# A change to a kernel

A Trainium2 kernel in Tile. Each change is traced through the code before it is run; then its result is given, and at the end why.

## The inputs

From the reference program:

~~~python
D_MODEL = 2048
BATCH = 1
SEQ = 512
DEPTH = 1
CHUNK = 64
Q_BLOCK = 128
D_SSM = D_MODEL // 2
SSD_HEADDIM = 64
SSD_HEADS = D_SSM // SSD_HEADDIM
SSD_GROUPS = 2
SSD_STATE = 128
SSD_CONV = 4
SSD_CONV_DIM = D_SSM + 2 * SSD_GROUPS * SSD_STATE
MLA_V = 128
MLA_HEADS = (D_MODEL - D_SSM) // MLA_V
MLA_NOPE = 128
MLA_ROPE = 64
MLA_Q_RANK = 512
MLA_KV_RANK = 256
ROPE_THETA = 10000.0
D_IN_PROJ = D_SSM + SSD_CONV_DIM + SSD_HEADS + MLA_Q_RANK + MLA_KV_RANK + MLA_ROPE
D_FF = 5632
FFN_CONV = 3
PLE_DIM = 256
NORM_EPS = 1e-6
kernel_name = "hybrid_ssd_mla_convffn_ple_block"
~~~

The reference program's inputs, by name, type and shape:

~~~text
x: float32 [1, 512, 2048]
p: float32 [1, 1, 512, 256]
positions: int32 [1, 512]
mix_norm_w: float32 [1, 2048]
w_in: float32 [1, 2048, 3408]
conv_w: float32 [1, 4, 1536]
conv_b: float32 [1, 1536]
dt_bias: float32 [1, 16]
a_log: float32 [1, 16]
d_skip: float32 [1, 16]
ssd_norm_w: float32 [1, 1024]
q_a_norm_w: float32 [1, 512]
w_q_b: float32 [1, 512, 1536]
kv_a_norm_w: float32 [1, 256]
w_kv_b: float32 [1, 256, 2048]
w_out: float32 [1, 2048, 2048]
ffn_norm_w: float32 [1, 2048]
w_ffn_up: float32 [1, 2048, 11264]
ffn_conv_w: float32 [1, 3, 11264]
ffn_conv_b: float32 [1, 11264]
w_ffn_down: float32 [1, 5632, 2048]
ple_norm_w: float32 [1, 2048]
w_ple_gate: float32 [1, 2048, 2048]
b_ple_gate: float32 [1, 2048]
w_ple_proj: float32 [1, 256, 2048]
ple_post_norm_w: float32 [1, 2048]
final_norm_w: float32 [2048]
~~~

## The kernel

This version passes the check below. Parts that the changes do not touch are left out, as marked.

~~~python
import math
from contextlib import ExitStack
import concourse.bass as bass
import concourse.tile as tile
from concourse import mybir
from concourse._compat import with_exitstack
F32 = mybir.dt.float32
F32R = mybir.dt.float32r
I32 = mybir.dt.int32
AF = mybir.ActivationFunctionType
ALU = mybir.AluOpType
AX = mybir.AxisListType
P = 128
S = 512
NT = S // P
DM = 2048
KT = DM // P
D_SSM = 1024
NH = 16
HD = 64
CH = 64
NST = 128
QR = 512
KVR = 256
MH = 8
NOPE = 128
ROPE = 64
VD = 128
DFF = 5632
PLE = 256
EPS = 1e-6
SCALE = 1.0 / math.sqrt(NOPE + ROPE)
BIG = 3.0e38
PI = 3.1415925
RND = 12582912.0
INV710 = 0.0014084508238220826
D710 = 6.0288706728107443e-05
INV2PI = 0.15915494309189535
C2A = 6.28125
C2B = 0.0019350051879882812
C2C = 3.019915981956753e-07
_LAYOUT = [
    ("ident", 128), ("mixg", 16), ("ones", 128), ("mhalf", 4),
    ("strict", 128), ("tri", 128), ("minmask", 128), ("freq", 1), ("sgn", 1),
    ("ffng", 16), ("pleg", 16), ("qag", 4), ("kvag", 2), ("ssdg", 8),
    ("convw", 48), ("convb", 12), ("dskip", 8), ("dtb", 1), ("alog", 1),
    ("fcw", 264), ("fcb", 88),
]
_OFF = {}
_o = 0
for _n, _w in _LAYOUT:
    _OFF[_n] = (_o, _w)
    _o += _w
NCONST = _o
NEARLY = 128 + 16 + 128 + 4
@with_exitstack
def block_kernel(ctx, tc, ins, out, dbg=None, stop=None):
    nc = tc.nc
    PS = bass.MemoryType.PSUM
    x, p, positions, consts = ins["x"], ins["p"], ins["positions"], ins["consts"]
    w_in, w_q_b, w_kv_b, w_out = ins["w_in"], ins["w_q_b"], ins["w_kv_b"], ins["w_out"]
    w_up, w_down = ins["w_ffn_up"], ins["w_ffn_down"]
    w_gate, w_proj = ins["w_ple_gate"], ins["w_ple_proj"]
    cpool = ctx.enter_context(tc.tile_pool(name="cpool", bufs=1))
    small = ctx.enter_context(tc.tile_pool(name="small", bufs=1))
    wpool = ctx.enter_context(tc.tile_pool(name="wpool", bufs=1))
    spool = ctx.enter_context(tc.tile_pool(name="spool", bufs=57))
    dpool = ctx.enter_context(tc.tile_pool(name="dpool", bufs=1, space=bass.MemoryType.DRAM))
    psum = ctx.enter_context(tc.tile_pool(name="psum", bufs=8, space=PS))
    cnt = [0]
    def nm(s):
        cnt[0] += 1
        return f"{s}_{cnt[0]}"
    def slot(name, dt=F32):
        return spool.tile([P, 512], dt, tag="s", name=nm(name))
    def bank(name):
        return psum.tile([P, 512], F32, tag="ps", name=nm(name))
    def tiny(name, w=4, bufs=6):
        return small.tile([P, w], F32, tag=f"t{w}_{bufs}", name=nm(name), bufs=bufs)
    def D(name, ap):
        if dbg is not None:
            dbg(nc, name, ap)
    cst = cpool.tile([P, NCONST], F32, name="cst")
    nc.scalar.dma_start(cst[:, :NEARLY], consts[:, :NEARLY])
    def C(name, a=0, b=None):
        o, w = _OFF[name]
        return cst[:, o + a:o + (w if b is None else b)]
    ident = C("ident")
    ones = C("ones")
    onesr = cpool.tile([P, P], F32R, name="onesr")
    nc.vector.tensor_copy(onesr, ones)
    def shaped(t, shape):
        if len(shape) == 2:
            return t[:, :shape[0] * shape[1]].rearrange("p (a b) -> p a b", a=shape[0])
        return t[:, :shape[0]]
    def wload(src, shape):
        raw = wpool.tile([P, 1024], F32, tag="raw", name=nm("raw"), bufs=3)
        v = shaped(raw, shape)
        nc.sync.dma_start(v, src)
        return v
    def wparts(shape):
        hi = wpool.tile([P, 1024], F32R, tag="hi", name=nm("whi"), bufs=3)
        lo = wpool.tile([P, 1024], F32R, tag="lo", name=nm("wlo"), bufs=3)
        return shaped(hi, shape), shaped(lo, shape)
    def wsplit(src, shape):
        raw = wload(src, shape)
        hi, lo = wparts(shape)
        nc.scalar.copy(hi, raw)
        nc.vector.tensor_tensor(lo, raw, hi.bitcast(F32), ALU.subtract)
        return hi, lo
    def wunit(w, k0, nk, c0, ncol):
        return wsplit(w[k0 * P:(k0 + nk) * P, c0:c0 + ncol].rearrange("(k p) c -> p k c", p=P),
                      (nk, ncol))
    class Stream:
        def __init__(self, specs):
            self.specs, self.i = specs, 0
            self.nxt = wunit(*specs[0])
        def get(self):
            cur = self.nxt
            self.i += 1
            self.nxt = wunit(*self.specs[self.i]) if self.i < len(self.specs) else None
            return cur
    def acc3(ps, a, b, first, last):
        nc.tensor.matmul(ps, a[0], b[0], start=first, stop=False)
        nc.tensor.matmul(ps, a[0], b[1], start=False, stop=False)
        nc.tensor.matmul(ps, a[1], b[0], start=False, stop=last)
    def cols(w, k, m):
        return w[0][:, k, m * P:(m + 1) * P], w[1][:, k, m * P:(m + 1) * P]
    def split(src, name, new=None):
        hi = (new or slot)(name + "h", F32R)
        lo = (new or slot)(name + "l", F32R)
        nc.scalar.copy(hi, src)
        nc.vector.tensor_tensor(lo, src, hi.bitcast(F32), ALU.subtract)
        return hi, lo
    def split_gain(src, g, name):
        hi = slot(name + "h", F32R)
        lo = slot(name + "l", F32R)
        nc.scalar.activation(hi, src, AF.Copy, scale=g)
        nc.vector.scalar_tensor_tensor(lo, src, g, hi.bitcast(F32), ALU.mult, ALU.subtract)
        return hi, lo
    class SumSq:
        def __init__(self, name):
            self.name, self.n, self.acc = name, 0, None
        def add(self, src):
            sq = slot(self.name + "sq")
            nc.scalar.activation(sq, src, AF.Square)
            if self.n == 0:
                self.acc = sq
            else:
                nc.gpsimd.tensor_tensor(self.acc, self.acc, sq, ALU.add)
            self.n += 1
        def tok(self, dim):
            ps = bank(self.name + "ss")
            for t in range(NT):
                nc.tensor.matmul(ps[:, t:t + 1], self.acc[:, t * P:(t + 1) * P], ones[:, 0:1],
                                 start=True, stop=True)
            ms = tiny("ms")
            nc.vector.tensor_scalar(ms, ps[:, :NT], 1.0 / dim, EPS, ALU.mult, ALU.add)
            self.rt = tiny("rt")
            nc.gpsimd.tensor_tensor(self.rt, ms, C("mhalf"), ALU.pow)
            return self.rt
        def diag(self):
            hi = small.tile([P, NT], F32R, tag="rth", name=nm("rth"), bufs=2)
            lo = tiny("rtl")
            nc.vector.tensor_copy(hi, self.rt)
            nc.vector.tensor_tensor(lo, self.rt, hi.bitcast(F32), ALU.subtract)
            self.dg = []
            for v in (hi.bitcast(F32), lo):
                d = slot("dg", F32R)
                nc.vector.tensor_tensor(d.rearrange("p (t q) -> p t q", t=NT),
                                        ident.unsqueeze(1).to_broadcast([P, NT, P]),
                                        v.unsqueeze(2).to_broadcast([P, NT, P]), ALU.mult)
                self.dg.append(d)
        def bcast(self):
            pb = bank(self.name + "bc")
            for i in range(2):
                nc.tensor.matmul(pb, onesr, self.dg[i], start=i == 0, stop=i == 1)
            rb = slot(self.name + "rb")
            nc.scalar.copy(rb, pb)
            return rb
    def drive(main, filler):
        debt = 0.0
        for wait in main:
            debt += wait
            while debt > 0.0 and filler is not None:
                d = next(filler, None)
                if d is None:
                    filler = None
                else:
                    debt -= d
    xd = dpool.tile([KT, P, S], F32, name="xd")
    ph1 = ctx.enter_context(ExitStack())
    ext = ph1.enter_context(tc.tile_pool(name="ext1", bufs=1))
    def eslot(name, dt=F32):
        return ext.tile([P, 512], dt, tag="e", name=nm(name), bufs=8)
    xg = []
    n0 = SumSq("n0")
    idle = slot("idle", mybir.dt.bfloat16)
    nc.vector.memset(idle, 0.0)
    nc.scalar.activation(slot("idle")[:, :8], idle[:, :8], AF.Copy, scale=0.0)
    pwarm = bank("warm")
    for _ in range(8):
        nc.tensor.matmul(pwarm, idle[:, :P], idle, start=True, stop=True)
    psA = [bank(f"pa{m}") for m in range(7)]
    wA = []
    xr = [None]
    def prep_x(kt):
        if kt == 0:
            xr[0] = shaped(wpool.tile([P, 1024], F32, tag="raw", name=nm("raw"), bufs=3), (NT, 256))
            for i in range(2):
                nc.sync.dma_start(xr[0][:, :, i * P:(i + 1) * P],
                                  x[:, i * P:(i + 1) * P].rearrange("(t p) f -> p t f", p=P))
        elif kt % 2 == 0:
            xr[0] = wload(x[:, kt * P:(kt + 2) * P].rearrange("(t p) f -> p t f", p=P), (NT, 256))
        pt = bank("xt")
        for t in range(NT):
            nc.tensor.transpose(pt[:, t * P:(t + 1) * P], xr[0][:, t, (kt % 2) * P:(kt % 2 + 1) * P], ident)
        xg.append(split_gain(pt, C("mixg", kt, kt + 1), "xg"))
        xt = slot("xt")
        nc.vector.tensor_copy(xt, pt)
        nc.gpsimd.dma_start(xd[kt], xt)
        n0.add(xt)
    def prep_w(kt):
        raw = wload(w_in[kt * P:(kt + 1) * P, 2560:3408], (848,))
        hi, lo = wparts((848,))
        for a, b, o in (((0, 256, 16), (256, 832, 16)) if kt == 0 else ((0, 832, 16),)) + ((832, 848, -832),):
            nc.scalar.copy(hi[:, a:b], raw[:, a + o:b + o])
            nc.vector.tensor_tensor(lo[:, a:b], raw[:, a + o:b + o], hi[:, a:b].bitcast(F32), ALU.subtract)
        wA.append((hi, lo))
    lead = 3
    nx = nw = 0
    for kt in range(KT):
        while nx < min(KT, kt + 1 + min(lead, kt + 1)):
            prep_x(nx)
            nx += 1
        while nw < min(KT, kt + 2):
            prep_w(nw)
            nw += 1
        if kt == 3:
            nc.sync.dma_start(cst[:, NEARLY:], consts[:, NEARLY:])
        if kt == KT - 1:
            n0.tok(DM)
            n0.diag()
        hi, lo = wA[kt]
        for m in range(7):
            if kt == KT - 1 and m == 5:
                rb0 = n0.bcast()
            c0, c1 = m * P, min(848, (m + 1) * P)
            acc3(psA[m][:c1 - c0], (hi[:, c0:c1], lo[:, c0:c1]), xg[kt], kt == 0, kt == KT - 1)
    order = [4, 5, 0, 1, 2, 3] + [-4, -3, -2, -1]
    st = Stream([(w_in, u * 4, 4, 1024 + g * 256, 256) for g in order for u in range(4)])
    nq, nk = SumSq("nq"), SumSq("nk")
    qa, kva = [], []
    for m in range(6):
        t = slot("qa")
        nc.vector.tensor_tensor(t, psA[m], rb0, ALU.mult)
        (qa if m < 4 else kva).append(t)
        (nq if m < 4 else nk).add(t)
    kd = slot("kd")
    nc.vector.tensor_tensor(kd[:80], psA[6][:80], rb0[:80], ALU.mult)
    D("qa", qa[0])
    D("kd", kd[:80])
    def softplus_dt():
# ... lines 264 to 268 left out
        ax = slot("ax")
        nc.vector.scalar_tensor_tensor(ax[:16], xb[:16], -1.0, xb[:16], ALU.mult, ALU.max)
        ex = slot("ex")
        nc.scalar.activation(ex[:16], ax[:16], AF.Exp, scale=-1.0)
        ea = tiny("ea", 1)
        nc.scalar.activation(ea[:16], C("alog")[:16], AF.Exp)
        den = slot("den")
# ... lines 276 to 283 left out
        nc.vector.scalar_tensor_tensor(pl[:16], pl[:16], 1.0, ex[:16], ALU.add, ALU.mult)
        nc.vector.tensor_scalar(xb[:16], xb[:16], 0.0, None, ALU.max)
        nc.vector.scalar_tensor_tensor(dta[:16], pl[:16], 2.0, xb[:16], ALU.mult, ALU.add)
        nc.vector.tensor_scalar(dta[32:48], dta[:16], ea[:16], -1.0, ALU.mult, ALU.mult)
# ... lines 288 to 290 left out
    xs = ext.tile([P, 8, S], F32, tag="big", name="xs", bufs=1)
# ... lines 292 to 294 left out
    def conv_x(j, ps):
        u = slot("u")
        nc.vector.tensor_tensor(u, ps, rb0, ALU.mult)
        o = slot("cv")
        cw = C("convw", j * 4, j * 4 + 4)
        nc.scalar.activation(o, u, AF.Identity, scale=cw[:, 3:4], bias=C("convb", j, j + 1))
        for d in (1, 2, 3):
            nc.vector.scalar_tensor_tensor(o[:, d:], u[:, :S - d], cw[:, 3 - d:4 - d], o[:, d:],
                                           ALU.mult, ALU.add)
        if j < 8:
            dst = xs[:, j]
        else:
            dst = slot("bc")
            bc[j - 8] = dst
        nc.scalar.activation(dst, o, AF.Silu)
        conv_done.add(j)
    def in_proj_rest():
        for g in order:
            ps = [bank("pd"), bank("pd")]
            for u in range(4):
                w = st.get()
                for m in range(2):
                    for k in range(4):
                        acc3(ps[m], cols(w, k, m), xg[u * 4 + k], u == 0 and k == 0, u == 3 and k == 3)
                if u == 3:
                    for m in range(2):
                        if g >= 0:
                            conv_x(g * 2 + m, ps[m])
                        else:
                            j = (g + 4) * 2 + m
                            zt[j] = slot("z")
                            nc.vector.tensor_tensor(zt[j], ps[m], rb0, ALU.mult)
                yield 5.2
    def rope_tables():
        posi = slot("posi", I32)
        nc.sync.dma_start(posi, positions[0:1, :].to_broadcast([P, S]))
        ang = slot("ang")
        nc.vector.tensor_copy(ang, posi)
        nc.vector.tensor_scalar(ang, ang, C("freq"), None, ALU.mult)
        q1 = slot("q1")
        nc.vector.tensor_scalar(q1, ang, INV710, RND, ALU.mult, ALU.add)
        nc.vector.tensor_scalar(q1, q1, RND, None, ALU.subtract)
        q1h = slot("q1h", F32R)
        nc.vector.tensor_copy(q1h, q1)
        q1l = slot("q1l")
        nc.vector.tensor_tensor(q1l, q1, q1h.bitcast(F32), ALU.subtract)
        nc.vector.scalar_tensor_tensor(ang, q1h.bitcast(F32), -710.0, ang, ALU.mult, ALU.add)
        nc.vector.scalar_tensor_tensor(ang, q1l, -710.0, ang, ALU.mult, ALU.add)
# ... lines 343 to 345 left out
        nc.vector.tensor_scalar(q3, q3, INV2PI, RND, ALU.mult, ALU.add)
        nc.vector.tensor_scalar(q3, q3, RND, None, ALU.subtract)
        for cc in (C2A, C2B, C2C):
            nc.vector.scalar_tensor_tensor(ang, q3, -cc, ang, ALU.mult, ALU.add)
# ... lines 350 to 353 left out
        nc.scalar.activation(cost, ang, AF.Sin, scale=0.5)
# ... lines 355 to 357 left out
        return sint, cost
    def rotate(dst, src, rows, co, si):
        tmp = slot("rt")
        for b0 in range(0, rows, 64):
            nc.vector.tensor_tensor(tmp[b0:b0 + 32], src[b0 + 32:b0 + 64], si[b0 + 32:b0 + 64], ALU.mult)
            nc.vector.tensor_tensor(tmp[b0 + 32:b0 + 64], src[b0:b0 + 32], si[b0:b0 + 32], ALU.mult)
        nc.vector.tensor_tensor(dst[:rows], src[:rows], co[:rows], ALU.mult)
        nc.vector.tensor_tensor(dst[:rows], dst[:rows], tmp[:rows], ALU.add)
    A = {}
# ... lines 367 to 389 left out
    def mla_split():
        A["kg"] = [split_gain(kva[j], C("kvag", j, j + 1), "kg") for j in range(2)]
        yield 0.0
        A["qg"] = [split_gain(qa[j], C("qag", j, j + 1), "qg") for j in range(4)]
        yield 3.0
# ... lines 395 to 400 left out
    dtt = small.tile([P, 4, 64], F32, name="dtt")
    cda = small.tile([P, 8, 16], F32, name="cda")
    dtt = small.tile([P, NT, 64], F32, name="dtt")
    cda = small.tile([P, NT, 16], F32, name="cda")
    adh = small.tile([P, NT, 16], F32R, name="adh")
    adl = small.tile([P, NT, 16], F32, name="adl")
    strictr = cpool.tile([P, P], F32R, name="strictr")
# ... lines 408 to 421 left out
    def h3(t, h=8):
        return t.rearrange("p (h d) -> p h d", h=h)
    def ssd_group(g):
        G = {}
# ... lines 426 to 428 left out
        def seg_a(q):
# ... lines 430 to 451 left out
            bt = v["bt"] = small.tile([P, P], F32, tag="bt", name=nm("bt"), bufs=2)
            nc.scalar.copy(bt, pb[:, :P])
            cbm = v["cbm"] = small.tile([P, P], F32, tag="cbm", name=nm("cbm"), bufs=2)
# ... lines 455 to 555 left out
    for _ in dense:
# ... lines 557 to 577 left out
    def mla_pair(hp):
# ... lines 579 to 635 left out
        def scores(i):
            rr = slice(i * 64, i * 64 + 64)
            for qb in range(NT):
                qs = slice(qb * P, (qb + 1) * P)
                n = (qb + 1) * P
                ps = bank("psc")
                if qb == 0:
                    nc.tensor.matmul(ps[:, :n], qf[i][:, qs], kf[i][:, :n], start=True, stop=False)
                    nc.tensor.matmul(ps[:, :n], qf[2][rr, qs], kr[rr, :n], start=False, stop=True)
                else:
                    acc3(ps[:, :n], (qn[i][0][:, qs], qn[i][1][:, qs]),
                         (kn[i][0][:, :n], kn[i][1][:, :n]), True, False)
                    nc.tensor.matmul(ps[:, :n], qst[i][:, qs], krh[:, :n], start=False, stop=False)
                    nc.tensor.matmul(ps[:, :n], qst[i][rr, qs], krl[rr, :n], start=False, stop=True)
                nc.vector.tensor_tensor(ps[:, qb * P:n], ps[:, qb * P:n], C("minmask"), ALU.min)
                mx = tiny("mx", 1, 8)
                nc.vector.reduce_max(mx, ps[:, :n], AX.X)
                nc.vector.tensor_scalar(mx, mx, -SCALE, None, ALU.mult)
                pr = slot("pr")
                sm = tiny("sm", 1, 8)
                nc.scalar.activation(pr[:, :n], ps[:, :n], AF.Exp, scale=SCALE, bias=mx, accum_out=sm)
                rs = tiny("rs", 1, 8)
                nc.vector.reciprocal(rs, sm)
                nc.vector.tensor_scalar(pr[:, :n], pr[:, :n], rs, None, ALU.mult)
                prob[i, qb] = pr
        pt_parts = {}
        def transposes(i):
            for kb in range(NT):
                pt = bank("pt")
                for qb in range(kb, NT):
                    nc.tensor.transpose(pt[:, qb * P:(qb + 1) * P], prob[i, qb][:, kb * P:(kb + 1) * P], ident)
                cs = slice(kb * P, S)
                if kb < 3:
                    ph, pl = slot("ph", F32R), slot("pl", F32R)
                    nc.scalar.copy(ph[:, cs], pt[:, cs])
                    nc.vector.tensor_tensor(pl[:, cs], pt[:, cs], ph[:, cs].bitcast(F32), ALU.subtract)
                    pt_parts[i, kb] = (ph, pl)
                else:
                    pf = small.tile([P, P], F32, tag="pf", name=nm("pf"), bufs=2)
                    nc.scalar.copy(pf, pt[:, cs])
                    pt_parts[i, kb] = pf
        def values(i):
            pv = bank("po")
            hc = slice(i * P, (i + 1) * P)
            for kb in range(NT):
                cs = slice(kb * P, S)
                pp = pt_parts[i, kb]
                if kb < 3:
                    acc3(pv[:, cs], (vp[kb][0][:, hc], vp[kb][1][:, hc]), (pp[0][:, cs], pp[1][:, cs]),
                         kb == 0, False)
                else:
                    nc.tensor.matmul(pv[:, cs], vp[kb][:, hc], pp, start=False, stop=True)
            j = hp * 2 + i
            if j == 0:
                ym[0] = ext.tile([P, 8, S], F32R, tag="big", name="ymh", bufs=1)
            hi, lo = ym[0][:, j], slot("ymlo", F32R)
            nc.scalar.copy(hi, pv)
            nc.vector.tensor_tensor(lo, pv, hi.bitcast(F32), ALU.subtract)
            y_parts[8 + j] = (hi, lo)
        scores(0)
        yield 5.0
        scores(1)
        yield 2.0
        transposes(0)
        yield 4.0 if hp else 10.0
        values(0)
        transposes(1)
        yield 6.0
        values(1)
    xT = [None] * KT
    def w_out_gen(half, st, done):
        for cu in range(8):
            ps = [bank("pw"), bank("pw")]
            for u in range(2):
                w = st.get()
                for m in range(2):
                    for k in range(4):
                        acc3(ps[m], cols(w, k, m), y_parts[half * 8 + u * 4 + k], u == 0 and k == 0,
                             u == 1 and k == 3)
                if u == 1:
                    for m in range(2):
                        j = cu * 2 + m
                        if xT[j] is None:
                            xT[j] = slot("xT")
                            nc.sync.dma_start(xT[j], xd[j])
                        nc.vector.tensor_tensor(xT[j], ps[m], xT[j], ALU.add)
                        done(j)
                yield 5.2
    def w_out_specs(half):
        return [(w_out, half * 8 + u * 4, 4, cu * 256, 256) for cu in range(8) for u in range(2)]
    pnd = dpool.tile([NT, 4, P, 512], F32, name="pnd")
    prs = small.tile([P, NT], F32, name="prs")
    def proj_gen():
        praw = wload(p.rearrange("(t p) f -> p t f", p=P), (NT, 256))
        pp = []
        for k in range(2):
            pt = bank("ppt")
            for t in range(NT):
                nc.tensor.transpose(pt[:, t * P:(t + 1) * P], praw[:, t, k * P:(k + 1) * P], ident)
            pp.append(split(pt, "pT"))
        yield 1.7
        pss = small.tile([P, NT, 4], F32, name="pss")
        for nb in range(4):
            w = wunit(w_proj, 0, 2, nb * 512, 512)
            for t in range(NT):
                ts = slice(t * P, (t + 1) * P)
                ps = bank("pp")
                for k in range(2):
                    acc3(ps, (pp[k][0][:, ts], pp[k][1][:, ts]), (w[0][:, k], w[1][:, k]), k == 0, k == 1)
                pr = slot("prj")
                nc.scalar.copy(pr, ps)
                nc.gpsimd.dma_start(pnd[t, nb], pr)
                nc.scalar.activation(pr, ps, AF.Square, accum_out=pss[:, t, nb:nb + 1])
            yield 5.2
        ms = tiny("ms")
        nc.vector.reduce_sum(ms, pss, AX.X)
        nc.vector.tensor_scalar(ms, ms, 1.0 / DM, EPS, ALU.mult, ALU.add)
        nc.gpsimd.tensor_tensor(prs, ms, C("mhalf"), ALU.pow)
    def chain(*gens):
        for g in gens:
            yield from g
    def mla():
        for hp in range(4):
            yield from mla_pair(hp)
    main = mla()
    gn = gate_norm(1)
    next(gn)
    next(main)
    next(gn)
    next(main)
    next(gn)
    fill = chain(w_out_gen(0, Stream(w_out_specs(0)), lambda j: None), proj_gen())
    drive(main, fill)
    for _ in fill:
        pass
    n1 = SumSq("n1")
    xg = [None] * KT
    def renorm(j, gname, nsum):
        xg[j] = split_gain(xT[j], C(gname, j, j + 1), "xg")
        nsum.add(xT[j])
    NCK = DFF // 512
    def up_specs(c):
        return [(w_up, u * 4, 4, part * DFF + c * 512 + h * 256, 256)
                for h in range(2) for part in range(2) for u in range(4)]
    def down_specs(c):
        return [(w_down, c * 4, 4, cu * 256, 256) for cu in range(8)]
    specs = w_out_specs(1) + up_specs(0)
    for c in range(NCK):
        specs += (up_specs(c + 1) if c + 1 < NCK else []) + down_specs(c)
    specs += [(w_gate, u * 2, 2, nb * 512, 512) for nb in range(4) for u in range(8)]
    st = Stream(specs)
    for _ in w_out_gen(1, st, lambda j: renorm(j, "ffng", n1)):
        pass
    D("x1", xT[5])
    ph1.close()
    ph2 = ctx.enter_context(ExitStack())
    ext2 = ph2.enter_context(tc.tile_pool(name="ext2", bufs=1))
    def fslot(name, dt=F32):
        return ext2.tile([P, 512], dt, tag="f", name=nm(name), bufs=16)
    rbf = [None]
    def ffn_conv(t, ps):
        u = fslot("u")
        nc.vector.tensor_tensor(u, ps, rbf[0], ALU.mult)
        o = fslot("o")
        cw = C("fcw", t * 3, t * 3 + 3)
        nc.scalar.activation(o, u, AF.Identity, scale=cw[:, 2:3], bias=C("fcb", t, t + 1))
        for d in (1, 2):
            nc.vector.scalar_tensor_tensor(o[:, d:], u[:, :S - d], cw[:, 2 - d:3 - d], o[:, d:],
                                           ALU.mult, ALU.add)
        return o
    def ffn_up(c):
        gp = []
        for h in range(2):
            pss = []
            for part in range(2):
                ps = [bank("pu"), bank("pu")]
                for u in range(4):
                    w = st.get()
                    for m in range(2):
                        for k in range(4):
                            acc3(ps[m], cols(w, k, m), xg[u * 4 + k], u == 0 and k == 0, u == 3 and k == 3)
                    if c == 0 and h == 0 and part == 1:
                        if u == 0:
                            n1.tok(DM)
                            n1.diag()
                        elif u == 1:
                            rbf[0] = n1.bcast()
                pss.append(ps)
            for m in range(2):
                t = c * 4 + h * 2 + m
                a = ffn_conv(t, pss[0][m])
                b = ffn_conv(44 + t, pss[1][m])
                nc.scalar.activation(a, a, AF.Silu)
                nc.vector.tensor_tensor(a, a, b, ALU.mult)
                gp.append(split(a, "g"))
                if t == 0:
                    D("g0", a)
        return gp
    n2 = SumSq("n2")
    def ffn_down(c, gp, last):
        for cu in range(8):
            w = st.get()
            for m in range(2):
                j = cu * 2 + m
                ps = bank("pn")
                for k in range(4):
                    acc3(ps, cols(w, k, m), gp[k], k == 0, k == 3)
                nc.vector.tensor_tensor(xT[j], ps, xT[j], ALU.add)
                if last:
                    renorm(j, "pleg", n2)
    gp = ffn_up(0)
    for c in range(NCK):
        gn = ffn_up(c + 1) if c + 1 < NCK else None
        ffn_down(c, gp, c == NCK - 1)
        gp = gn
    D("x2", xT[5])
    ph2.close()
    ext3 = ctx.enter_context(tc.tile_pool(name="ext3", bufs=1))
    bcs = []
    for name in ("ple_post_norm_w", "b_ple_gate", "final_norm_w"):
        b = ext3.tile([P, DM], F32, name=name)
        nc.sync.dma_start(b, ins[name][0:1, :].to_broadcast([P, DM]))
        bcs.append(b)
    pwb, bgb, fwb = bcs
    fss = small.tile([P, NT, 4], F32, name="fss")
    fms = small.tile([P, NT], F32, name="fms")
    xk, pn = {}, {}
    def x_back(nb, t):
        px = bank("pxt")
        for j in range(4):
            nc.tensor.transpose(px[:, j * P:(j + 1) * P], xT[nb * 4 + j][:, t * P:(t + 1) * P], ident)
        xk[t, nb] = slot("xk")
        nc.scalar.copy(xk[t, nb], px)
    def embed(nb, t):
        cs = slice(nb * 512, (nb + 1) * 512)
        pn[t, nb] = slot("pn")
        nc.sync.dma_start(pn[t, nb], pnd[t, nb])
        nc.vector.scalar_tensor_tensor(pn[t, nb], pn[t, nb], prs[:, t:t + 1], pwb[:, cs], ALU.mult, ALU.mult)
    rt2 = [None]
    gts = {}
    def gate_a(t, nb, ps):
        gt = gts[t, nb] = ext3.tile([P, 512], F32, tag="gt", name=nm("gt"), bufs=4)
        nc.vector.scalar_tensor_tensor(gt, ps, rt2[0][:, t:t + 1], bgb[:, nb * 512:(nb + 1) * 512],
                                       ALU.mult, ALU.add)
        nc.scalar.activation(gt, gt, AF.Sigmoid)
    def gate_b(t, nb):
        cs = slice(nb * 512, (nb + 1) * 512)
        gt, o = gts[t, nb], pn[t, nb]
        nc.vector.tensor_tensor(o, gt, o, ALU.mult)
        nc.vector.tensor_tensor(o, xk[t, nb], o, ALU.add)
        nc.scalar.activation(gt, o, AF.Square, accum_out=fss[:, t, nb:nb + 1])
        if nb < 3:
            nc.gpsimd.tensor_tensor(o, o, fwb[:, cs], ALU.mult)
        if nb == 2:
            nc.vector.reduce_sum(fms[:, t:t + 1], fss[:, t, :3], AX.X)
            nc.vector.tensor_scalar(fms[:, t:t + 1], fms[:, t:t + 1], 1.0 / DM, EPS, ALU.mult, ALU.add)
    frs = {}
    def final_a(t):
        ms = tiny("fm", 1, 4)
        nc.vector.tensor_scalar(ms, fss[:, t, 3:4], 1.0 / DM, fms[:, t:t + 1], ALU.mult, ALU.add)
        frs[t] = tiny("fr", 1, 4)
        nc.gpsimd.tensor_tensor(frs[t], ms, C("mhalf", 0, 1), ALU.pow)
    def final_b(t, nb):
        cs = slice(nb * 512, (nb + 1) * 512)
        o, fr = pn[t, nb], frs[t]
        if nb == 3:
            nc.vector.scalar_tensor_tensor(o, o, fr, fwb[:, cs], ALU.mult, ALU.mult)
        elif nb == 2 and t == NT - 1:
            nc.vector.tensor_scalar(o, o, fr, None, ALU.mult)
        else:
            nc.scalar.activation(o, o, AF.Copy, scale=fr)
        (nc.scalar if nb == 1 and t == NT - 1 else nc.sync).dma_start(out[t * P:(t + 1) * P, cs], o)
    def gate_mm(ps, t, w, kt):
        ts = slice(t * P, (t + 1) * P)
        acc3(ps, (xg[kt][0][:, ts], xg[kt][1][:, ts]), (w[0][:, kt % 2], w[1][:, kt % 2]),
             kt == 0, kt == KT - 1)
    for nb in range(4):
        ps = [bank("pg") for _ in range(NT)]
        late = 3 if nb == 3 else 0
        for u in range(8 - late):
            w = st.get()
            for k in range(2):
                for t in range(NT):
                    gate_mm(ps[t], t, w, u * 2 + k)
            if nb == 0 and u >= 1 and u <= 4:
                for t in range(NT):
                    x_back(u - 1, t)
            if nb == 0 and u == 5:
                rt2[0] = n2.tok(DM)
            if u == 4:
                for t in range(NT):
                    embed(nb, t)
        if late:
            ws = [st.get() for _ in range(late)]
            with tc.manual_schedule():
                for t in range(NT):
                    for i, w in enumerate(ws):
# ... lines 933 to 942 left out
                for i in (2, 0, 1, 3):
                    final_b(NT - 1, i)
        else:
            for t in range(NT):
                gate_a(t, nb, ps[t])
            for t in range(NT):
                gate_b(t, nb)
_INV_FREQ = [
# ... lines 951 to 959 left out
_W = ["w_in", "w_q_b", "w_kv_b", "w_out", "w_ffn_up", "w_ffn_down", "w_ple_gate", "w_ple_proj"]
def _arrays(inputs):
# ... lines 962 to 964 left out
    def cols(v):
        return v.reshape(-1, P).T
    def pad(v):
        o = np.zeros((P, v.shape[1]), f)
        o[:v.shape[0]] = v
        return o
    i, j = np.arange(P)[:, None], np.arange(P)[None, :]
    fr = np.array(_INV_FREQ, f)
    parts = {
        "ident": np.eye(P, dtype=f),
        "ones": np.ones((P, P), f),
        "mhalf": np.full((P, 4), -0.5, f),
        "strict": (i > j).astype(f),
        "tri": (i <= j).astype(f),
        "minmask": np.where((i < CH) & (j >= CH), -BIG, BIG).astype(f),
        "freq": np.tile(fr, 4)[:, None],
        "sgn": np.where((np.arange(P) % 64) < 32, 1.0, -1.0).astype(f)[:, None],
        "mixg": cols(a["mix_norm_w"]), "ffng": cols(a["ffn_norm_w"]), "pleg": cols(a["ple_norm_w"]),
        "qag": cols(a["q_a_norm_w"]), "kvag": cols(a["kv_a_norm_w"]), "ssdg": cols(a["ssd_norm_w"]),
        "convw": a["conv_w"].reshape(4, 12, P).transpose(2, 1, 0).reshape(P, 48),
        "convb": cols(a["conv_b"]),
        "dskip": np.repeat(a["d_skip"].reshape(8, 2), HD, axis=1).T,
        "dtb": pad(a["dt_bias"].reshape(16, 1)), "alog": pad(a["a_log"].reshape(16, 1)),
        "fcw": a["ffn_conv_w"].reshape(3, 88, P).transpose(2, 1, 0).reshape(P, 264),
        "fcb": cols(a["ffn_conv_b"]),
    }
    d = {"consts": np.ascontiguousarray(np.concatenate([parts[n] for n, _ in _LAYOUT], axis=1))}
    d["x"] = a["x"].reshape(S, DM)
    d["p"] = a["p"].reshape(S, PLE)
# ... lines 994 to 1000 left out
def kernel(**inputs):
# ... lines 1002 to 1008 left out
    for name, a in _arrays(inputs).items():
        arrays[f"in_{name}_dram"] = a
        aps[name] = nc.dram_tensor(f"in_{name}_dram", a.shape, _mybir.dt.from_np(a.dtype),
                                   kind="ExternalInput").ap()
    out = nc.dram_tensor("out_0_dram", (S, DM), F32, kind="ExternalOutput").ap()
# ... lines 1014 to 1018 left out
~~~

## The check

Each version is built for the chip and then run in the instruction-level simulator with its race detector on. The run must end, and the outputs must be finite and agree with the reference within bounds. A version can fail by a data race, a semaphore race, a deadlock, NaN or inf, wrong values, a read of memory that it has not written, or a refusal by the build. The simulator fills memory that was never written with NaN and refuses most reads of bytes that still belong to an earlier tile. Tile gives a tile its slot at its first write; tiles of one tag take their slots in the order in which the code first writes them, while other ready work may be reordered; a deadlock over slots is found when the kernel is built. The race detector takes semaphore waits and drains, with what follows from them, as order. Queue order serves between TensorE's matmuls and transposes, except in the row-tile case below; on another engine it does not order a compute instruction's write after an earlier compute instruction's read, whatever the distance. It also counts as data races, when nothing orders them, two engines on one PSUM bank and 32-partition quadrant, reads included; two matmuls from different row tiles of one tiling mode into one bank and quadrant; and two Pool instructions in which different Q7 cores both read or both write the same 16 partitions, the cores being counted from each operand's start partition. A wait on an engine's compute instruction covers its earlier compute instructions. Most reads of SBUF or PSUM bytes last written under another tensor's name are refused, padding included.

## Change 1, to the kernel above

~~~diff
--- before.py
+++ after.py
@@ -6,6 +6,8 @@
 from concourse._compat import with_exitstack
 F32 = mybir.dt.float32
 F32R = mybir.dt.float32r
+F16 = mybir.dt.float16
+BF16 = mybir.dt.bfloat16
 I32 = mybir.dt.int32
 AF = mybir.ActivationFunctionType
 ALU = mybir.AluOpType
@@ -31,6 +33,8 @@
 EPS = 1e-6
 SCALE = 1.0 / math.sqrt(NOPE + ROPE)
 BIG = 3.0e38
+EXPO = 0x7F800000
+XMAX = 45.26
 PI = 3.1415925
 RND = 12582912.0
 INV710 = 0.0014084508238220826
@@ -71,8 +75,8 @@
     def nm(s):
         cnt[0] += 1
         return f"{s}_{cnt[0]}"
-    def slot(name, dt=F32):
-        return spool.tile([P, 512], dt, tag="s", name=nm(name))
+    def slot(name, dt=F32, shape=(512,)):
+        return spool.tile([P, *shape], dt, tag="s", name=nm(name))
     def bank(name):
         return psum.tile([P, 512], F32, tag="ps", name=nm(name))
     def tiny(name, w=4, bufs=6):
@@ -94,13 +98,13 @@
             return t[:, :shape[0] * shape[1]].rearrange("p (a b) -> p a b", a=shape[0])
         return t[:, :shape[0]]
     def wload(src, shape):
-        raw = wpool.tile([P, 1024], F32, tag="raw", name=nm("raw"), bufs=3)
+        raw = wpool.tile([P, 1024], F32, tag="raw", name=nm("raw"), bufs=6)
         v = shaped(raw, shape)
         nc.sync.dma_start(v, src)
         return v
     def wparts(shape):
         hi = wpool.tile([P, 1024], F32R, tag="hi", name=nm("whi"), bufs=3)
-        lo = wpool.tile([P, 1024], F32R, tag="lo", name=nm("wlo"), bufs=3)
+        lo = wpool.tile([P, 1024], F32R, tag="lo", name=nm("wlo"), bufs=2)
         return shaped(hi, shape), shaped(lo, shape)
     def wsplit(src, shape):
         raw = wload(src, shape)
@@ -178,6 +182,32 @@
             rb = slot(self.name + "rb")
             nc.scalar.copy(rb, pb)
             return rb
+    onesb = cpool.tile([P, P], BF16, name="onesb")
+    nc.vector.memset(onesb, 1.0)
+    junk = cpool.tile([P, 1024], BF16, name="junk")
+    def scale_sum(st16):
+        tot = bank("tot")[:, :1]
+        nc.tensor.matmul(tot, onesb, st16, start=True, stop=True)
+        return tot
+    def scale_of(tot, f):
+        t = small.tile([P, 1], F32, tag="sct", name=nm("sct"), bufs=4)
+        p = small.tile([P, 1], F32, tag="scp", name=nm("scp"), bufs=12)
+        q = small.tile([P, 1], F32, tag="scq", name=nm("scq"), bufs=8)
+        nc.vector.tensor_scalar(t, tot, f, 1e-30, ALU.mult, ALU.max)
+        nc.vector.tensor_scalar(p.bitcast(I32), t.bitcast(I32), EXPO, None, ALU.bitwise_and)
+        nc.vector.tensor_scalar(q.bitcast(I32), t.bitcast(I32), EXPO, EXPO, ALU.bitwise_and, ALU.bitwise_xor)
+        return p, q
+    def stat16(st):
+        s16 = small.tile([P, 1], BF16, tag="st16", name=nm("st16"), bufs=4)
+        with nc.allow_low_precision("a bound, used for a power of two"):
+            nc.vector.reduce_sum(s16, st, AX.X)
+        return s16
+    def pair16(src, q, new=None):
+        w = src.shape[1]
+        t = slot("h16", F16, (2, 512))
+        nc.scalar.activation(t[:, 0], src, AF.Copy, scale=q)
+        nc.vector.scalar_tensor_tensor(t[:, 1], src, q, t[:, 0], ALU.mult, ALU.subtract)
+        return t[:, 0], t[:, 1]
     def drive(main, filler):
         debt = 0.0
         for wait in main:
@@ -206,7 +236,7 @@
     xr = [None]
     def prep_x(kt):
         if kt == 0:
-            xr[0] = shaped(wpool.tile([P, 1024], F32, tag="raw", name=nm("raw"), bufs=3), (NT, 256))
+            xr[0] = shaped(wpool.tile([P, 1024], F32, tag="raw", name=nm("raw"), bufs=6), (NT, 256))
             for i in range(2):
                 nc.sync.dma_start(xr[0][:, :, i * P:(i + 1) * P],
                                   x[:, i * P:(i + 1) * P].rearrange("(t p) f -> p t f", p=P))
@@ -774,17 +804,77 @@
         xg[j] = split_gain(xT[j], C(gname, j, j + 1), "xg")
         nsum.add(xT[j])
     NCK = DFF // 512
+    class Scaled:
+        AHEAD = 6
+        def __init__(self, specs):
+            self.specs, self.loaded, self.done = specs, 0, 0
+            self.raw, self.parts, self.st, self.p, self.q = {}, {}, {}, {}, {}
+        def load(self, upto):
+            while self.loaded < min(upto, len(self.specs)):
+                i = self.loaded
+                w, k0, nk, c0, ncol = self.specs[i]
+                r = self.raw[i] = wpool.tile([P, 1024], F32, tag="raw", name=nm("raw"), bufs=6)
+                nc.sync.dma_start(shaped(r, (nk, ncol)),
+                                  w[k0 * P:(k0 + nk) * P, c0:c0 + ncol].rearrange("(k p) c -> p k c", p=P))
+                g = i // 4
+                if i % 4 == 0:
+                    self.st[g] = small.tile([P, 4], F32, tag="wst", name=nm("wst"), bufs=3)
+                nc.scalar.activation(junk, r, AF.Abs, accum_out=self.st[g][:, i % 4:i % 4 + 1])
+                if i % 4 == 3:
+                    self.st[g] = stat16(self.st[g])
+                self.loaded += 1
+        def scale(self, g):
+            if g in self.st and g not in self.p and self.loaded >= 4 * g + 4:
+                self.p[g], self.q[g] = scale_of(scale_sum(self.st.pop(g)), 2.0 ** -13)
+        def split(self, i):
+            if i in self.raw and i // 4 in self.q:
+                r, q = self.raw.pop(i), self.q[i // 4]
+                t = wpool.tile([P, 2, 1024], F16, tag="hi", name=nm("w16"), bufs=3)
+                nc.scalar.activation(t[:, 0], r, AF.Copy, scale=q)
+                nc.vector.scalar_tensor_tensor(t[:, 1], r, q, t[:, 0], ALU.mult, ALU.subtract)
+                self.parts[i] = t
+        def start(self):
+            for i in range(self.AHEAD):
+                self.load(i + 1)
+                if i == 4:
+                    self.scale(0)
+                yield
+            self.split(0)
+            yield
+        def step(self, ncol):
+            i = self.done
+            self.split(i + 1)
+            self.load(i + 1 + self.AHEAD)
+            t = self.parts.pop(i).rearrange("p s (k c) -> p s k c", c=ncol)
+            return (t[:, 0], t[:, 1]), i // 4
+        def after(self):
+            i = self.done
+            if i % 4 == 2:
+                self.scale(i // 4 + 1)
+            self.done += 1
     def up_specs(c):
         return [(w_up, u * 4, 4, part * DFF + c * 512 + h * 256, 256)
                 for h in range(2) for part in range(2) for u in range(4)]
     def down_specs(c):
         return [(w_down, c * 4, 4, cu * 256, 256) for cu in range(8)]
-    specs = w_out_specs(1) + up_specs(0)
+    fspecs = up_specs(0)
     for c in range(NCK):
-        specs += (up_specs(c + 1) if c + 1 < NCK else []) + down_specs(c)
-    specs += [(w_gate, u * 2, 2, nb * 512, 512) for nb in range(4) for u in range(8)]
-    st = Stream(specs)
-    for _ in w_out_gen(1, st, lambda j: renorm(j, "ffng", n1)):
+        fspecs += (up_specs(c + 1) if c + 1 < NCK else []) + down_specs(c)
+    fw = Scaled(fspecs)
+    gst = tiny("gst", 1, 1)
+    nc.vector.tensor_reduce(gst, C("ffng"), AX.X, ALU.max, apply_absolute_value=True)
+    gp, gq = scale_of(scale_sum(stat16(gst)), XMAX * 2.0 ** -13)
+    gs = small.tile([P, KT], F32, name="gs")
+    nc.vector.tensor_scalar(gs, C("ffng"), gq, None, ALU.mult)
+    cup = small.tile([P, 1], F32, name="cup")
+    nc.vector.tensor_scalar(cup, gp, 0.25, None, ALU.mult)
+    ahead = fw.start()
+    n = 0
+    for _ in w_out_gen(1, Stream(w_out_specs(1)), lambda j: n1.add(xT[j])):
+        n += 1
+        if n >= 10:
+            next(ahead, None)
+    for _ in ahead:
         pass
     D("x1", xT[5])
     ph1.close()
@@ -792,62 +882,76 @@
     ext2 = ph2.enter_context(tc.tile_pool(name="ext2", bufs=1))
     def fslot(name, dt=F32):
         return ext2.tile([P, 512], dt, tag="f", name=nm(name), bufs=16)
-    rbf = [None]
-    def ffn_conv(t, ps):
-        u = fslot("u")
-        nc.vector.tensor_tensor(u, ps, rbf[0], ALU.mult)
+    n1.tok(DM)
+    n1.diag()
+    rb1 = n1.bcast()
+    for j in range(KT):
+        t = fslot("xn")
+        nc.vector.scalar_tensor_tensor(t, xT[j], gs[:, j:j + 1], rb1, ALU.mult, ALU.mult)
+        h = slot("x16", F16, (2, 512))
+        nc.scalar.copy(h[:, 0], t)
+        nc.vector.tensor_tensor(h[:, 1], t, h[:, 0], ALU.subtract)
+        xg[j] = (h[:, 0], h[:, 1])
+    def ffn_conv(t, ps, taps):
         o = fslot("o")
-        cw = C("fcw", t * 3, t * 3 + 3)
-        nc.scalar.activation(o, u, AF.Identity, scale=cw[:, 2:3], bias=C("fcb", t, t + 1))
+        nc.scalar.activation(o, ps, AF.Identity, scale=taps[:, 2:3], bias=C("fcb", t, t + 1))
         for d in (1, 2):
-            nc.vector.scalar_tensor_tensor(o[:, d:], u[:, :S - d], cw[:, 2 - d:3 - d], o[:, d:],
+            nc.vector.scalar_tensor_tensor(o[:, d:], ps[:, :S - d], taps[:, 2 - d:3 - d], o[:, d:],
                                            ALU.mult, ALU.add)
         return o
     def ffn_up(c):
-        gp = []
+        gv, gst = [], small.tile([P, 4], F32, tag="gst", name=nm("gst"), bufs=2)
         for h in range(2):
-            pss = []
+            oo = []
             for part in range(2):
                 ps = [bank("pu"), bank("pu")]
                 for u in range(4):
-                    w = st.get()
+                    w, g = fw.step(256)
                     for m in range(2):
                         for k in range(4):
                             acc3(ps[m], cols(w, k, m), xg[u * 4 + k], u == 0 and k == 0, u == 3 and k == 3)
-                    if c == 0 and h == 0 and part == 1:
-                        if u == 0:
-                            n1.tok(DM)
-                            n1.diag()
-                        elif u == 1:
-                            rbf[0] = n1.bcast()
-                pss.append(ps)
+                    fw.after()
+                taps = small.tile([P, 6], F32, tag="taps", name=nm("taps"), bufs=3)
+                t = part * 44 + c * 4 + h * 2
+                nc.vector.tensor_scalar(taps, C("fcw", t * 3, t * 3 + 6), fw.p[g], cup, ALU.mult, ALU.mult)
+                oo.append([ffn_conv(t + m, ps[m], taps[:, m * 3:m * 3 + 3]) for m in range(2)])
             for m in range(2):
-                t = c * 4 + h * 2 + m
-                a = ffn_conv(t, pss[0][m])
-                b = ffn_conv(44 + t, pss[1][m])
+                a, b = oo[0][m], oo[1][m]
                 nc.scalar.activation(a, a, AF.Silu)
                 nc.vector.tensor_tensor(a, a, b, ALU.mult)
-                gp.append(split(a, "g"))
-                if t == 0:
+                i = h * 2 + m
+                nc.scalar.activation(junk[:, :512], a, AF.Abs, accum_out=gst[:, i:i + 1])
+                gv.append(a)
+                if c == 0 and i == 0:
                     D("g0", a)
-        return gp
+        return gv, stat16(gst)
+    def ffn_gate(gv, s16):
+        p, q = scale_of(scale_sum(s16), 2.0 ** -13)
+        return [pair16(a, q) for a in gv], p
     n2 = SumSq("n2")
-    def ffn_down(c, gp, last):
+    def ffn_down(c, gp, pg, last):
+        inv = None
         for cu in range(8):
-            w = st.get()
+            w, g = fw.step(256)
+            if cu % 4 == 0:
+                inv = small.tile([P, 1], F32, tag="inv", name=nm("inv"), bufs=3)
+                nc.vector.tensor_scalar(inv, fw.p[g], pg, 0.25, ALU.mult, ALU.mult)
             for m in range(2):
                 j = cu * 2 + m
                 ps = bank("pn")
                 for k in range(4):
                     acc3(ps, cols(w, k, m), gp[k], k == 0, k == 3)
-                nc.vector.tensor_tensor(xT[j], ps, xT[j], ALU.add)
+                nc.vector.scalar_tensor_tensor(xT[j], ps, inv, xT[j], ALU.mult, ALU.add)
                 if last:
                     renorm(j, "pleg", n2)
-    gp = ffn_up(0)
+            fw.after()
+    cur = ffn_gate(*ffn_up(0))
     for c in range(NCK):
-        gn = ffn_up(c + 1) if c + 1 < NCK else None
-        ffn_down(c, gp, c == NCK - 1)
-        gp = gn
+        nxt = ffn_up(c + 1) if c + 1 < NCK else None
+        if c == NCK - 1:
+            st = Stream([(w_gate, u * 2, 2, nb * 512, 512) for nb in range(4) for u in range(8)])
+        ffn_down(c, *cur, c == NCK - 1)
+        cur = ffn_gate(*nxt) if nxt else None
     D("x2", xT[5])
     ph2.close()
     ext3 = ctx.enter_context(tc.tile_pool(name="ext3", bufs=1))
~~~

### Trace

1. Hunks in order.
- New dtypes F16 and BF16, constants EXPO and XMAX; `slot` takes a shape (tag "s", spool, 57 slots).
- `wload` and `prep_x`: tag "raw" goes from 3 to 6 slots. `wparts`: tag "lo" goes from 3 to 2 slots, "hi" stays at 3.
- New `onesb`, `junk`, `scale_sum` (one PSUM bank), `scale_of` (tags sct, scp, scq), `stat16`, `pair16`.
- New class `Scaled` (tags raw, wst, st16, hi). The FFN weights leave `Stream`; the w_out second half and w_gate each get a `Stream` of their own.
- The x normalisation moves ahead of the FFN as fp16 pairs. `ffn_conv` reads PSUM with scaled taps. `ffn_up`, `ffn_gate` and `ffn_down` carry scales. The gate `Stream` is made before the last `ffn_down`.

2. Shapes of the reused slots. `wpool.tile([P, 2, 1024], F16, tag="hi")` is 2·1024·2 = 4096 B, equal to the [P, 1024] F32R tile. `slot("h16", F16, (2, 512))` is 2048 B, equal to a [P, 512] F32 slot. Neither tag grows. "raw" adds 3·4096 B, "lo" gives back 4096 B, `junk` takes 2048 B and `onesb` 256 B, so these add about 10.3 KiB. Visible parts: spool 114 KiB, wpool 24+12+8 = 44 KiB, an ext pool near 32 KiB, constants about 4.4 KiB, the 128-wide cpool tiles about 1 KiB. With `junk` that is near 198 KiB of the roughly 208 KiB that the Trainium skill's SBUF page gives as usable. The `small` tiles are not counted here, and left-out lines may hold more, so no total is formed.

3. Scale arithmetic. t has exponent field E. `p` keeps the exponent: 2^(E−127). `q` is (t & EXPO) ^ EXPO, field 255−E: 2^(128−E). So p·q = 2. A weight times q and an activation times q' make a product that needs p·p'/4, which is the 0.25 in `cup` and `inv`. For `ffn_up`, gs carries gq, and taps multiply by `fw.p[g]` and `cup` = gp/4. The bias is added after the scaled tap, unscaled. The values agree.

4. Group indices in `Scaled`. `start` loads units 0 to 5; at i = 4 five are loaded, so `scale(0)` needs 4 and fires; then `split(0)`. `step` at i = 0 does `split(1)` and loads unit 6. `after` at i = 2 calls `scale(1)`; loaded = 9, at least 8, so q[1] exists. `step` at i = 3 then does `split(4)`, whose q is q[1]. Up units come 16 per chunk and down units 8, both multiples of 4, so group g does not straddle an `ffn_up` part (4 units) or a half of `ffn_down` (`cu % 4 == 0`). Each part set of `taps` uses the g of its own four units.

5. Does "raw" with 6 slots deadlock between `Stream` and `Scaled`? `w_out_gen` yields per u, 16 times. At n = 10 unit 0 of `Scaled` loads, and at n = 15 unit 5. Stream units 11 to 15 come between, and each raw dies at its own hi and lo writes. Stream's last raw (index 15) comes in the 15th `get`, before unit 5, with five `Scaled` raws held: 5+1 = 6. Unit 5 then takes that slot once the split is done. In steady state, after `split(i+1)` the raws i+2 to i+6 are five, and the load adds a sixth only after the split. Before the last `ffn_down` five raws are held, and the gate stream's first raw is the sixth. No cycle here.

6. "hi" with 3 slots in the FFN: parts i and i+1 live, i−1 released by matmuls already written. In the last `ffn_down` the gate unit 0 keeps one hi, leaving two for i and i+1; split of i+1 waits only for i−1's matmuls, which come earlier. This works.

7. "lo" with 2 slots in the early phases. In the first loop, `while nw < min(KT, kt + 2)` keeps wA[kt] and wA[kt+1]. lo[kt+1] reuses lo[kt−1], whose readers were written in trip kt−1. `Stream.get` keeps cur and nxt. Writing nxt for unit i+1 reuses lo[i−1], whose matmuls were written before this `get`. Two suffice. `mla_pair`'s weight loading and `ssd_group` are left out in part, so their holdings are not judged.

8. "lo" in the tail. The loop at nb = 3 has `late = 3`, so `range(8 - late)` consumes units 24 to 28 of the gate `Stream`, with unit 29 waiting in `nxt`. Then comes `ws = [st.get() for _ in range(late)]`:
- first get: cur = 29, writes hi and lo of 30;
- second get: cur = 30, writes hi and lo of 31;
- third get: cur = 31, nxt = None.
No matmul stands between these gets. So lo29, lo30 and lo31 are all first written before any reader of the three. With "lo" at 3 slots each had its own. With `bufs=2`, lo29 and lo30 fill both, once 27 and 28 are released. lo31 must wait for lo29's release.

9. When is lo29 released? Its readers are within `with tc.manual_schedule(): for t in range(NT): for i, w in enumerate(ws):`. The inner body is left out, but the header fixes the nest: t outside, the three units inside. `gate_mm` reads `w[1]` in `acc3`. For t = 0 the order is ws[0], ws[1], ws[2]; lo29 = ws[0][1] is read again for t = 1, 2 and 3, for each token block has its own xg slice and bank. The last reader of lo29 is thus at t = 3. The t = 0 accumulation with ws[2] reads lo31.

10. The cycle: lo31's write needs a slot, the slot needs lo29's last matmul at t = 3, that matmul stands behind t = 0's ws[2] matmul in the manual order, and that matmul needs lo31's data. Could the scheduler hoist ws[0] for t = 1 to 3? The manual schedule holds the written order. Could another slot serve? "lo" is allocated only in `wparts` with `bufs=2` in the printed lines, and `Scaled` uses "hi" only, so no slot is freed elsewhere. The cycle is closed.

11. Remaining places. `hi` in the tail has 3 slots for 29, 30 and 31, enough. The spool in the last down: xT 16, new xg 32, four pair slots, two squares: 54 of 57. `junk` is written and never read, and only ScalarE writes it. `stat16` wraps its BF16 reduction in `allow_low_precision`. The matmul operands in the FFN are both fp16, and the fp16 pairs are produced in full before use. PSUM operands of `ffn_conv` are one tensor input each on VectorE. Whether `tensor_reduce` takes `apply_absolute_value` is a builder matter which the Trainium skill does not say.

12. Weighing. The arithmetic and the group bookkeeping hold, and the raw and hi tags have enough slots. The "lo" reduction does not fit the final `ws` list, which needs three low parts live together under a fixed t-outer order. This occurs on every schedule and is found at the build. A space refusal is possible but cannot be shown. The forecast is a slot deadlock.

Verdict before the run: it deadlocks (chance of passing: 4 in 100).

### Result

The version deadlocked.

~~~text
DeadlockException: Deadlock detected!
Tile wlo_2948_17164 (needed by I-17166, InstTensorTensor from kernel.py::113) is waiting for a slot of tag 'lo' of pool 'wpool' (bufs=2); all of that tag's slots are held by wlo_2938_17116, wlo_2945_17158.
If the tiles on a line above must be live at the same time, raise bufs= for their tag or give some of them another tag.
  line 1118, in kernel: with _tile.TileContext(nc) as tc:
~~~

## Trying a fix

Steps 8 to 10 found this fault: `wlo_2948_17164` is the low part of gate unit 31, and the two holders, `wlo_2938_17116` and `wlo_2945_17158`, belong to units 29 and 30. Unit 31 needs a third place, which idle "raw" slots supply without new space.

~~~diff
--- before.py
+++ after.py
@@ -103,17 +103,17 @@
         nc.sync.dma_start(v, src)
         return v
-    def wparts(shape):
+    def wparts(shape, tag="lo", bufs=2):
         hi = wpool.tile([P, 1024], F32R, tag="hi", name=nm("whi"), bufs=3)
-        lo = wpool.tile([P, 1024], F32R, tag="lo", name=nm("wlo"), bufs=2)
+        lo = wpool.tile([P, 1024], F32R, tag=tag, name=nm("wlo"), bufs=bufs)
         return shaped(hi, shape), shaped(lo, shape)
-    def wsplit(src, shape):
+    def wsplit(src, shape, *where):
         raw = wload(src, shape)
-        hi, lo = wparts(shape)
+        hi, lo = wparts(shape, *where)
         nc.scalar.copy(hi, raw)
         nc.vector.tensor_tensor(lo, raw, hi.bitcast(F32), ALU.subtract)
         return hi, lo
-    def wunit(w, k0, nk, c0, ncol):
+    def wunit(w, k0, nk, c0, ncol, *where):
         return wsplit(w[k0 * P:(k0 + nk) * P, c0:c0 + ncol].rearrange("(k p) c -> p k c", p=P),
-                      (nk, ncol))
+                      (nk, ncol), *where)
     class Stream:
         def __init__(self, specs):
@@ -950,5 +950,6 @@
         nxt = ffn_up(c + 1) if c + 1 < NCK else None
         if c == NCK - 1:
-            st = Stream([(w_gate, u * 2, 2, nb * 512, 512) for nb in range(4) for u in range(8)])
+            st = Stream([(w_gate, u * 2, 2, nb * 512, 512) + (("raw", 6) if nb == 3 and u == 7 else ())
+                         for nb in range(4) for u in range(8)])
         ffn_down(c, *cur, c == NCK - 1)
         cur = ffn_gate(*nxt) if nxt else None
~~~

Only gate unit 31 changes its tag. Its low part follows the last raw load and takes one of six equal 4096 B slots, so units 29 and 30 keep both "lo" slots and the cycle opens without adding space. No later raw load waits behind it. The message reached the tail, which speaks against an earlier deadlock. A numeric or race fault in the fp16 path may still have been hidden. Chance of passing: 80 in 100.

The patched version passed the check.

The run confirms that a third place for the low part of unit 31 ends the deadlock. It does not show the order in the left-out inner body, and the patched version was not run on a chip. The patch cures the fault for the check, adds no wait in the printed lines and keeps the whole change. It gives up one idle "raw" slot in the tail. The printed lines show no second place to mend.

## Why change 1 failed

The rule is the message's own: a tile waits while all slots of its tag are held. The list `ws` collects three units before any of them is used, and the manual order, with t outside, reads all three for t = 0 before the last read of unit 29, so their low parts need three slots at once. The kernel before the change had the same tail and was protected by `bufs=3` on "lo". That the units are read again up to the last t, in the written order, stays likely, because the inner body is left out.

On a chip. The build stops while the instructions are being ordered, so no program exists and nothing reaches a chip.

The trace in hindsight. The forecast was right. Step 8 decided it by listing the gets, and steps 9 and 10 closed the cycle.

Step 5 has one false count: "the raws i+2 to i+6 are five, and the load adds a sixth". After `split(i+1)` the raws held are i+2 to i+5, four, and the load of i+6 makes five. At i = 0 these are 2 to 5, then 6. The conclusion of step 5 stands.

Steps 9 and 10 rested on the left-out inner body and on a guess that `manual_schedule` holds the written order; the results agree with both without showing either. The pass of the patched version answers what steps 2, 7 and 11 left open: the tiles fit with no space given back, the left-out weight holdings do not deadlock with two "lo" slots, and the builder takes `apply_absolute_value`.

To carry over. When a change lowers `bufs` on a tag, look at every place that collects several of its tiles before using them, such as a list of prefetched units, and count the tiles live there, not only in the steady loop.
